# A change to a kernel

A Trainium2 kernel in raw Bass. Each change is traced through the code before it is run; then its result is given, and at the end why.

## The inputs

From the reference program:

~~~python
D_MODEL = 1024
BATCH = 1
SEQ = 256
DEPTH = 2
GRID_W = 64
CTX_LEN = 256
N_Q_HEADS = 8
N_KV_HEADS = 2
GQA_GROUP = N_Q_HEADS // N_KV_HEADS
HEAD_DIM = 64
WINDOW = 128
ATT_BLOCK = 128
ROPE_BASE = 10000.0
Q_DIM = N_Q_HEADS * HEAD_DIM
KV_DIM = N_KV_HEADS * HEAD_DIM
SG_GROUPS = 8
SG_HEAD = 64
SG_WIDTH = SG_GROUPS * SG_HEAD
SG_CHUNK = 128
EVEN_IN = Q_DIM + 2 * KV_DIM + 2 * SG_WIDTH
EVEN_MIX = Q_DIM + SG_WIDTH
CONV_WIDTH = D_MODEL
CONV_K = 3
N_GROUPS = 4
EXPERTS_PER_GROUP = 8
N_EXPERTS = N_GROUPS * EXPERTS_PER_GROUP
TOP_K_IN_GROUP = 2
EXPERT_HIDDEN = D_MODEL // 2
MOE_BLOCK = 128
N_EVEN = (DEPTH + 1) // 2
N_ODD = DEPTH // 2
EPS = 1e-6
NEG_INF = -1e30
FNET_GROUPS = 4
FNET_GROUP_DIM = 128
FNET_WIDTH = FNET_GROUPS * FNET_GROUP_DIM
NA_HEADS = 8
NA_HEAD_DIM = 64
NA_WIDTH = NA_HEADS * NA_HEAD_DIM
NA_KH = 8
NA_KW = 16
NA_SCALE = NA_HEAD_DIM ** -0.5
MLA_HEADS = 8
MLA_Q_LORA = 256
MLA_KV_LORA = 128
MLA_NOPE_DIM = 64
MLA_ROPE_DIM = 32
MLA_V_DIM = 64
def setup_inputs(seed=0):
    out = dict(first_inputs(seed))
    for name, value in second_inputs(seed + 1).items():
        if name != "x":
            out[name + "_2"] = value
    return out
def setup_inputs(seed=0):
    import zlib
    import numpy as np
    out = dict(_drawn_inputs(seed))
    spreads = {}
    factors = {'attn_sink': 8.0,
     'b_router_group': 8.0,
     'b_router_expert': 6.199,
     'c_ctx_2': 3.522,
     'ln_in_g_2': 2.775,
     'b_mod_2': 3.321,
     'mla_q_norm_g_2': 8.0,
     'mla_kv_norm_g_2': 8.0,
     'w_qr_2': 5.008,
     'na_rpb_2': 8.0}
    for name, (base, spread) in spreads.items():
        noise = np.random.default_rng([zlib.crc32(name.encode()), seed]).standard_normal(out[name].shape)
        drawn = base * np.exp(spread * noise) if base else spread * noise
        out[name] = jnp.asarray(drawn.astype(out[name].dtype))
    for name, factor in factors.items():
        out[name] = (out[name] * factor).astype(out[name].dtype)
    return out
~~~

## The kernel

This version passes the check below. Parts that the changes do not touch are left out, as marked.

~~~python
import math
from contextlib import ExitStack
import concourse.bass as bass
import numpy as np
from concourse import mybir
F32 = mybir.dt.float32
I32 = mybir.dt.int32
U32 = mybir.dt.uint32
ALU = mybir.AluOpType
ACT = mybir.ActivationFunctionType
AXX = mybir.AxisListType.X
P = 128
D = 1024
KD = D // P
T = 256
TB = T // P
# ... lines 17 to 58 left out
for _name, _n in STAGES:
    FIRST[_name] = _at
    _at += _n
STRIPS = _at
def places(stage, kind):
    return [FIRST[stage] + i for i, x in enumerate(ORDER.get(stage, "E" * dict(STAGES)[stage])) if x == kind]
MODS = [(FIRST["ada0a"] + i, 0, 4 * i, 2) for i in range(4)]
_sets = [(0, 16 + 4 * i, 1) for i in range(8)] + [(1, 4 * i, 1) for i in range(4)]
MODS += [(s, *x) for s, x in zip(places("even", "M"), _sets)]
ATT_MOD = len(MODS)
MODS += [(s, 2, 4 * i, 2) for i, s in enumerate(places("even_att", "E"))]
EVEN_OUT_MOD = len(MODS)
MODS += [(s, *x) for s, x in zip(places("even_out", "M"), _sets[9:])]
_sets = [(1, 16 + 4 * i, 1) for i in range(8)] + [(2, 24 + 4 * i, 2) for i in range(6)]
ROUTE_MOD = {0: len(MODS)}
MODS += [(s, *x) for s, x in zip(places("route0", "M"), _sets)]
ODD_MOD = len(MODS)
MODS += [(s, *x) for s, x in zip(places("odd", "M"), _sets[5:9] + [(3, 4 * i, 2) for i in range(4)])]
ROUTE_MOD[1] = len(MODS)
MODS += [(s, *x) for s, x in zip(places("route1", "M"), _sets[9:])]
LATE_MOD = len(MODS)
MGROUPS = [(0, 4), (4, 9), (ATT_MOD, 6), (EVEN_OUT_MOD, 3), (ROUTE_MOD[0], 5), (ODD_MOD, 8), (ROUTE_MOD[1], 5)]
MGROUPS += [(LATE_MOD + a, n) for a, n in ((0, 3), (3, 3), (6, 2))]
MGROUP = {a + i: (g, i) for g, (a, n) in enumerate(MGROUPS) for i in range(n)}
_late = [s for stage in ("l0_ffn", "l1_ffn") for s in places(stage, "M")]
MODS += [(s, 3, 16 + 4 * i, 1) for i, s in enumerate(_late)]
BLOCKS = [0, 2, 3, 1] + list(range(4, UNITS))
def units():
    out, done = [], 0
    for b in BLOCKS:
        hot = b < HOT // 2
        n, c = (2, HOT_C) if hot else (4, COLD_C)
        out.append((2 * b if hot else 4 * b - HOT, n, c, done))
        done += n
    return out
CONTEXT_STEPS = {
    "in_a": 1, "in_b": 1, "in_c": 1, "in_d": 1, "in_e": 1, "d0": 1, "a1": 3, "b1": 7, "c1": 3, "d1": 3,
    "a2": 1, "b2": 2, "c2": 2, "d2": 2, "a3": 1, "b3": 1, "c3": 1, "d3": 2, "a4": 5, "b4": 2, "c4": 6, "d4": 4,
    "a5": 5, "b5": 4, "c5": 4, "d5": 4, "a6": 2, "b6": 2, "c6": 2, "d6": 2, "a7": 2, "b7": 2, "c7": 2, "d7": 2, "a8": 2, "b8": 2,
    "c8": 2, "d8": 3, "n1_1b": 1, "a9": 2, "b9": 2, "c9": 2, "d9": 1,
    "a10": 1, "b10": 2, "c10": 2, "d10": 4, "a11": 4, "b11": 1, "c11": 2, "d11": 4, "a12": 1, "b12": 1,
    "d12": 1, "a13": 4, "b13": 2, "c13": 2, "d13": 4, "a14": 4, "b14": 2, "c14": 2, "d14": 4, "a15": 3,
    "b15": 1, "c15": 2, "d15": 3, "a16": 3, "b16": 1, "c16": 2, "d16": 2, "a17": 2, "b17": 2, "c17": 2,
    "d17": 5, "final_b": 1, "final_c": 9,
}
HALF = T // 2
EARLY = 2
def lin_order():
    one = lambda name, who, a=0: [(name, a + j, w) for j, w in enumerate(who)]
    out = one("even_q", "DDDD") + one("even_k", "D") + one("even_v", "D") + one("even_rope", "DDDDD")
    out += one("even_u", "AAAA") + one("even_z", "AA") + one("even_gate", "DD") + one("even_out", "D" * KD)
    out += one("route0", "D") + one("turn0", "AAAA") + one("rank0", "D") + one("rows0", "DD")
# ... lines 111 to 118 stand in the diff
        out += one(f"mk{l}", "A" * 8) + one(f"mv{l}", "A" * TB)
        out += [x for x in merge if x not in early] + one(f"out{l}", "D" * KD) + one(f"up{l}", "DD" * UPS)
        out += one(f"down{l}", "D" * KD)
    return out
GROUP, LAST, TAKER, TAKEN = {}, {}, [], []
for _name, _j, _w in lin_order():
    GROUP[_name, _j] = LAST[_name] = len(TAKER)
    TAKER.append(_w)
    TAKEN.append(TAKER.count(_w))
LIN_BANKS = 4
NORMS = ["n1_0", "n2_0", "n1_1", "n2_1", "final", "ln_in",
         "cq0", "ckv0", "ln1_0", "ln2_0", "cq1", "ckv1", "ln1_1", "ln2_1"]
SHIFTED = ("ln1_0", "ln2_0", "ln1_1", "ln2_1")
SHIFT_BY = 4
NCHUNK = {n: 2 if n[:2] == "cq" else 1 if n[:3] == "ckv" else KD for n in NORMS}
NBASE, NMEAN, NSTAT, NOUT, NMID, NXC = {}, {}, {}, {}, {}, {}
_b = _m = _o = _d = _x = _s = 0
for _n in NORMS:
    NBASE[_n], NSTAT[_n], NMEAN[_n], NOUT[_n], NMID[_n], NXC[_n] = _b, _s, _m, _o, _d, _x
    _b += 0 if _n in SHIFTED else NCHUNK[_n]
    _d += 0 if _n == "final" else NCHUNK[_n]
    _s += _n != "final"
    if _n == "ln_in":
        _m += 1
        _x += KD
    if _n[:2] in ("n1", "n2") or _n == "ln2_1":
        _o += KD
ATT, _u = {}, 0
for _n, _q in [(n, 2) for n in ("even", "na0", "mla0", "na1", "mla1")]:
    ATT[_n] = (_q, _u)
    _u += _q * HEADS
PAIR_HEADS = (0, 1, 4, 5)
def side_order():
    out = []
    out += [(("mean", "in"), "D"), (("var", "in"), "A")]
    run = lambda name, who: [((name, j), w) for j, w in enumerate(who)]
    def attend(name, n):
        seq = []
        for t in range(n + 3):
            seq += [(("s", name, t), "A")] if t < n else []
            seq += [(("pv", name, t - 3), "D")] if t >= 3 else []
            seq += [(("turn", name, t - 2), "A")] if 2 <= t < n + 2 else []
        return seq
    out += run("f", "DD") + run("dft", "AAAA") + run("idft", "DDDD") + run("nq", "DDDD") + run("nk", "AAAA") + run("nv", "AA")
    out += attend("na", 8) + run("low", "DDDD") + [(("var", "cq"), "A"), (("var", "ckv"), "A")] + run("mv", "DD")
    for hg in range(2):
        for h in range(4 * hg, 4 * hg + 4):
            out += [(("mq", h), "A"), (("mk", h), "A")]
        out += attend(f"mla{hg}", 4)
    for i in range(3 * KD):
        out += [(("gate", i), "A"), (("branch", i), "D")]
    out += run("out", "D" * KD) + [(("mean", "ln1"), "D"), (("var", "ln1"), "A")]
    for j in range(KF):
        out += [(("ffg", j), "A"), (("ffu", j), "D")]
    return out + run("down", "D" * KD) + [(("mean", "ln2"), "D"), (("var", "ln2"), "A")] + run("nk1", "AAAA") + run("low1", "DD") \
        + [(("var", "ckv1"), "A")] + run("nv1", "AA") \
        + run("mk1", "AAAA") + run("mv1", "DD")
# ... lines 176 to 236 left out
TC, N_TC = columns([("dft", TB * T), ("cd", P), ("sd", P), ("cos", T), ("sin", T)])
def build_program(nc, stream, par, tab_a, tab_b, wsp_d, xt, ctx2t, out):
    with ExitStack() as ctx:
# ... lines 240 to 245 left out
        A = sb("A", [P, KD, 2 * T])
# ... lines 247 to 249 left out
        MODP = sb("MODP", [P, 2, NMOD, 2])
        GSC = sb("GSC", [P, 5, KD])
        SILC = sb("SILC", [P, 2, KD, 58])
        FG = sb("FG", [P, KD, 2])
        FB = sb("FB", [P, KD, 2])
        EPS = sb("EPS", [P, 3])
        OPEN = sb("OPEN", [P, 1])
        MX = sb("MX", [P, 2, HEADS])
        NM = sb("NM", [P, 2, HEADS])
        SM = sb("SM", [P, 2, HEADS])
        ES = sb("ES", [P, 2, HEADS])
        BN = sb("BN", [P, TB, 10])
        FLAG = sb("FLAG", [P, 2], I32)
        ORDI = sb("ORDI", [P, 2, EXPERTS], I32)
        SMX, SNM, SSM = sb("SMX", [P, 2]), sb("SNM", [P, 2, 2]), sb("SSM", [P, 2, 2])
        work = sb("work", [P, 17152])
        spill = nc.dram_tensor("spill", (P, 2 * 5120), F32, kind="Internal").ap()
        bank = [ctx.enter_context(nc.psum_tensor(f"bank{i}", [P, 512], F32)) for i in range(8)]
        def par_(name, a=0, n=None):
            o, full = PAR[name]
            return par_sb[:, o + a:o + (full if n is None else a + n)]
        def tab(where, name, a=0, n=None):
            o, full = where[name]
            return tab_sb[:, o + a:o + (full if n is None else a + n)]
        def cut(v, shape):
            if len(shape) == 2:
                v = v.rearrange("p (a b) -> p a b", b=shape[1])
            if len(shape) == 3:
                v = v.rearrange("p (a b c) -> p a b c", b=shape[1], c=shape[2])
            return v
        def wk(at, *shape):
            return cut(work[:, at:at + int(np.prod(shape))], shape)
        def tk(at, *shape):
            return cut(tab_sb[:, at:at + int(np.prod(shape))], shape)
        ident, ones, before = par_("ident"), par_("ones"), par_("before")
        SQ, MEAN, RSTD, RSTD2 = wk(15360, 2, 512), wk(16128, T), wk(16896, T), wk(14336, 2 * T)
        QRAW, QK, KV_K = wk(0, 5, T), wk(1280, 5, T), wk(2560, 2 * T)
        V1, U1, Z1 = wk(3072, 4, P), wk(3584, 4, T), wk(4608, TB, 512)
        PR1, PT1 = wk(5632, 3, 512), wk(7168, 2, 512)
        CAT, WSP, TMP1 = wk(8704, KD, T), wk(10752, HEADS, P), wk(11776, 2, T)
        HT, SIL, HE = wk(0, TB, D), wk(2048, HID), wk(2560, 4, P)
        GE, SPT, SPT2, ROWS = wk(3072, TB, P), wk(3328, T), wk(3584, T), wk(3840, 4, T)
        HTOK_O, GW_O = wk(3840, HID), wk(4352, TB, P)
        G3, DIAG = wk(3328, EXPERTS, EXPERTS), [wk(3840, 4, P), wk(3328, 4, P)]
        RK, MM, GG = wk(4864, TB, 34), wk(4932, TB, 34), wk(5000, TB, 34)
        LG, GL8, MX8, V8 = wk(5068, TB, ROUTES), wk(5140, TB, 8), wk(5156, TB, 8), wk(5172, TB, 8)
        IX8, IE8 = wk(5188, TB, 8).bitcast(U32), wk(5204, TB, 8).bitcast(U32)
        IXF, IEF = wk(5220, TB, 8), wk(5236, TB, 8)
        SML = wk(5252, TB, 16)
        GM, ME, O0, O1 = wk(5284, TB, 32), wk(5348, TB, 32), wk(5412, TB, 32), wk(5476, TB, 32)
        MS, CMAX = wk(5540, 32), wk(5572, 1)
        KEY, POS, CAP, BASE, ORD = (wk(5576 + 32 * i, 32) for i in range(5))
        Z, SC, SU = wk(5736, TB, 32), wk(5800, TB, 2), wk(5804, TB, 2)
        XG = lambda k: A[:, k, 0:P]
# ... lines 304 to 310 stand in the diff
        LOW = YB[2]
        PR2, PT2 = wk(12288, 3, 512), wk(14336, 2, 512)
        XSUM = wk(15616, T)
        GAINS = lambda k: tk(1280 + P * k, P) if k < KD - 1 else wk(15616, P)
        MG, SG = wk(0, KD, T), wk(14336, 2, 512)
        GATED, BRANCH = [wk(at, 4, P) for at in (5120, 5632)], [wk(at, 4, P) for at in (15360, 15872)]
        HB, HBT = wk(0, KF, T), wk(5632, PAIR, 4, P)
        GATE, UP, PARTS, PSUM2 = wk(11264, 4, P), wk(11776, 4, P), tk(1280, 6, P), tk(2048, P)
        pieces = lambda at: wk(at, 2, T)
        WSUM = [[pieces(at) for at in (13312, 13824, 14336)], [pieces(at) for at in (14848, 12288, 12800)],
                [pieces(14848), A[:, 0:2, 0:T], A[:, 2:4, 0:T]],
                [pieces(at) for at in (2048, 2560, 3072)], [pieces(at) for at in (3584, 4096, 4608)]]
        RT = wk(12288, 2, 512)
        SGE = wk(16384, EARLY, T)
        QT = wk(12288, 2, T)
        SHIFT, SQSUM, DEV2 = wk(12544, T), wk(13056, T), wk(16384, T)
        MROW = [wk(at, 512) for at in (8704, 9216, 0, 512, 9984, 4224, 15360, 16384, 13824, 16384)]
        MOD_BANK = (4, 6, 2, 5, 4, 6, 5, 4, 4, 4)
        cring = wk(5888, QRING, QTILES * P)
        cXS, cSQS, cMEAN, cRSTD = (wk(9984 + T * i, T) for i in range(4))
        SUMS = dict.fromkeys(("ln1", "ln2"), (cXS, cSQS, cMEAN, cRSTD, wk(11008, KD, T)))
        SUMS["in"] = (*(wk(12288 + T * i, T) for i in range(4)), wk(13312, KD, T))
        cSB = wk(10240, 2, T)
        cPR = [wk(at, 2, T) for at in (16384, 15360, 15872)]
        cRT = wk(16384, 2, T)
        S0 = 11008
        cSQ = wk(S0, KD, T)
        cFT, cFU, cTAB = wk(S0, TB, 512), wk(S0 + 1024, 4, T), wk(S0 + 3072, 768)
        cNQ, cNK, cV = wk(S0, 4, T), wk(S0 + 1024, 4, T), wk(S0 + 2048, TB, 512)
        cPT = wk(S0 + 3072, 4, P)
        cLOW, cLSQ, cV2, cPT2 = wk(S0, 4, T), wk(S0 + 1024, 3, T), wk(S0 + 1024, TB, 512), wk(S0 + 2048, 4, P)
        cV3 = wk(S0 + 3072, TB, 512)
        cY0, cY1, cY2 = tk(0, 4, T), [wk(S0 + 3584, 2, T), tk(1024, 2, T)], wk(S0 + 2560, 4, T)
        cMG, cSG = wk(S0, KD, T), wk(S0 + 2048, 2, T)
        cHB = lambda j: wk(S0 + T * j, T) if j < 17 else tk(T * (j - 17), T)
        cX, cA = X[:, :, T:2 * T], A[:, :, T:2 * T]
        par_in, x_in, taba_in, tabb_in, wsp_in = (sem(n) for n in ("par_in", "x_in", "taba_in", "tabb_in", "wsp_in"))
        ctx2_in, out_sent = sem("ctx2_in"), sem("out_sent")
        strip_in = [[sem(f"strip{h}_in{i}") for i in range(RING)] for h in "ab"]
        strip_used = sem("strip_used")
        silc_ready, eps_ready = sem("silc_ready"), sem("eps_ready")
        lin_ready = sem("lin_ready")
        taken = {"D": sem("taken_by_vector"), "A": sem("taken_by_scalar")}
        sum_ready, xc_ready, sq_ready, sq_used = (sem(n) for n in ("sum_ready", "xc_ready", "sq_ready", "sq_used"))
        mid_ready, norm_out, std_ready = (sem(n) for n in ("mid_ready", "norm_out", "std_ready"))
        xsum_ready, x_done, a_again = (sem(n) for n in ("xsum_ready", "x_done", "a_again"))
        square_made, square_added, var_ready = sem("square_made"), sem("square_added"), sem("var_ready")
        mod_taken, silc_zero, mod_done = sem("mod_taken"), sem("silc_zero"), sem("mod_done")
        mod_raw, mod_copied = sem("mod_raw"), sem("mod_copied")
        wsum_ready, wsum_used, wsum_last = sem("wsum_ready"), sem("wsum_used"), sem("wsum_last")
        ffn_scalar, ffn_vector = sem("ffn_scalar"), sem("ffn_vector")
        at_s, at_nm, at_p, at_t, at_ptc = (sem(n) for n in ("at_s", "at_nm", "at_p", "at_t", "at_ptc"))
        at_pn, at_pv, at_y, at_es = (sem(n) for n in ("at_pn", "at_pv", "at_y", "at_es"))
# ... lines 364 to 380 left out
        c_taken = {"D": sem("c_taken_by_vector"), "A": sem("c_taken_by_scalar")}
# ... lines 382 to 390 left out
        def last_taken(eng, stage):
            end = LAST[stage]
            for w in "DA":
                n = TAKER[:end + 1].count(w)
                if n:
                    eng.wait_ge(taken[w], n)
        def wait_taken(eng, stage, j):
            g = GROUP[stage, j]
            eng.wait_ge(taken[TAKER[g]], TAKEN[g])
# ... lines 400 to 524 left out
        def _(pool):
# ... lines 526 to 538 left out
            for l in range(2):
                saved = spill[:, 5120 * l:5120 * l + 5120]
                pool.wait_ge(c_spilled, 16 * 9)
                last_taken(pool, f"idft{l}")
# ... lines 543 to 557 left out
        def _(pe):
# ... lines 559 to 565 left out
            def tile(stage, n, width=1):
                at = n % TILES
                v = strip(places(stage, "E")[n // TILES], 2 * at // TILES)
                return v[:, at * P:(at + width) * P]
# ... lines 570 to 577 left out
            def group(stage, j):
                g = GROUP[stage, j]
                if g >= LIN_BANKS:
                    pe.wait_ge(taken[TAKER[g - LIN_BANKS]], TAKEN[g - LIN_BANKS])
                return bank[g % LIN_BANKS]
            def linear(stage, j, n, lhs, rhs, K, at=0, rows=P, wait=None):
                b = group(stage, j)
                for k in range(K):
                    if wait:
                        wait(k)
                    m = mm(b[0:rows, at:at + n], lhs(k), rhs(k), k == 0, k == K - 1, tells=k == K - 1)
                m.then_inc(lin_ready, 1)
# ... lines 590 to 601 left out
            def context():
# ... lines 603 to 655 left out
                for g in range(4):
                    for blk in range(TB):
                        wait_ctx(pe, "f", blk)
                    clinear(("dft", g), T, lambda k: cFT[:, k, g * P:(g + 1) * P], lambda k: cTAB[:, k * T:(k + 1) * T], TB)
                    yield
                for g in range(4):
                    wait_ctx(pe, "dft", g)
                    two_parts(cgroup("idft", g), lambda k: cTAB[:, 512 + k * P:512 + (k + 1) * P], cFU[:, g, :]).then_inc(c_lin, 1)
                    yield
                wait_ctx(pe, "idft", 3)
                for name, at in (("nq", 32), ("nk", 64)):
# ... lines 667 to 670 left out
                for blk in range(TB):
                    clinear(("nv", blk), 512, lambda k: cA[:, k, blk * P:(blk + 1) * P], lambda k: ctile("l0_na", 96 + 4 * k, 4), KD,
# ... lines 673 to 699 left out
                wait_ctx(pe, "nq", 3)
                wait_ctx(pe, "nv", 1)
# ... lines 702 to 813 left out
            def mod_rows(n):
                st, which, _, _ = MODS[n]
                g, i = MGROUP[n]
                b, s, last = bank[MOD_BANK[g]], 26 - 2 * i, i == MGROUPS[g][1] - 1
                for k in range(KD):
                    q = 32 * (k % 4)
                    m = mm(b[q:q + 32, :], SILC[:, which // 2, k, s:s + 32], strip(st, k // 4)[:, k * 512:(k + 1) * 512],
# ... lines 821 to 972 left out
            for j in range(4):
                linear("even_q", j, T, lambda k: tile("even", j * KD + k), lambda k: A[:, k, 0:T], KD,
# ... lines 975 to 978 left out
            linear("even_k", 0, 2 * T, lambda k: tile("even", 32 + k), lambda k: A[:, k, :], KD)
# ... lines 980 to 986 left out
            for j in range(5):
                wait_taken(pe, "even_k" if j == 4 else "even_q", 0 if j == 4 else j)
                linear("even_rope", j, T, lambda k: tab(TA, "swap"), lambda k: QRAW[:, j, :], 1)
            beside("in_a")
            for j in range(4):
                linear("even_u", j, T, lambda k: tile("even", 48 + j * KD + k), lambda k: A[:, k, 0:T], KD)
# ... lines 993 to 997 left out
            for blk in range(TB):
                linear("even_z", blk, 512, lambda k: A[:, k, blk * P:(blk + 1) * P],
# ... lines 1000 to 1025 left out
            for j in range(KD):
                linear("even_out", j, T, lambda k: tile("even_out", j * KD + k), lambda k: CAT[:, k, :], KD)
# ... lines 1028 to 1203 left out
                    if u == 1:
                        pe.wait_ge(mod_taken, 10 if l else 6)
                    unit(l, u)
                pe.wait_ge(route_made, flagged(l))
                full = pe.value_load(FLAG[0:1, l:l + 1], min_val=0, max_val=1)
                unit(l, UNITS - 1)
                assert not any(s is strip_used for s, _ in owed)
                from_bb[l] = nc.cur_bb
                pe.br_cond(full > 0, f"general{l}", f"after_moe{l}")
                nc.switch_bb(f"after_moe{l}")
            from_bb = {}
            def general(l):
                nc.switch_bb(f"general{l}", parent=from_bb[l])
                first = FIRST[f"moe{l}"]
                pe.wait_ge(res_added, 4 * UNITS * (l + 1))
                with pe.Fori(0, PASSES - 1) as p:
                    over_pass(over[l], p, first,
                              lambda i, j: pe.wait_ge(over_in[l][j], p * (16 * PAIRS) + i * 16 + 16), over_used[l])
                pe.wait_ge(over[l]["res_added"], 70 * (PASSES - 1))
                pe.br(f"after_moe{l}")
            moe(0)
            beside("n1_1")
            norm("n1_1", T)
            beside("n1_1b")
            for j in range(3 * KD):
                linear("odd_in", j, T, lambda k: tile("odd", j * KD + k), lambda k: A[:, k, 0:T], KD,
                       wait=normed("n1_1") if j == 0 else None)
                if j % 4 == 3:
                    used()
                    at = (0, 1, 3, 5, 7, 8, 8)
                    for n in range(ODD_MOD + at[j // 4], ODD_MOD + at[j // 4 + 1]):
                        mod_rows(n)
                    beside(f"odd{j}")
            mod_columns(5)
            pe.wait_ge(cv_ready, KD)
            for j in range(KD):
                linear("odd_out", j, T, lambda k: tile("odd", 192 + j * KD + k), lambda k: CV[:, k, :], KD)
                if j % 4 == 3:
                    used()
            norm("n2_1", T)
            wait_ctx(pe, "out", 3)
            route_mods(1, 0, 2)
            moe(1)
            final_sums()
            beside("final_b")
            base = NBASE["ln_in"]
            for k in range(KD):
                pe.wait_ge(sq_ready, base + k + 1)
                mm(bank[6][:, 0:T], ones, SQ[:, (base + k) % 2, 0:T], False, k == KD - 1, tells=True).then_inc(sq_used, 1)
            beside("final_c")
            assert next(thread, None) is None
            for l in range(2):
# ... lines 1256 to 1265 stand in the diff
                        wait_taken(pe, f"f{l}", blk)
                    linear(f"dft{l}", g, T, lambda k: FT[:, k, g * P:(g + 1) * P],
# ... lines 1268 to 1279 stand in the diff
                used()
                for blk in range(kw // P):
                    linear(f"nv{l}", blk, 512, lambda k: A[:, k, blk * P:(blk + 1) * P],
                           lambda k: tile(st, 96 + 4 * k, 4), KD)
                used()
                last_taken(pe, f"nv{l}")
                pe.wait_ge(c_back, 64 * l + 32)
                for h in range(2):
                    strip(FIRST[f"l{l}_bias"], h)
                attention(f"na{l}",
                          lambda h, b: NQ[64 * (h % 2):64 * (h % 2) + 64, h // 2, b * P:(b + 1) * P],
                          lambda h: NK[64 * (h % 2):64 * (h % 2) + 64, h // 2, :],
                          lambda kb, h: V2[:, kb, h * 64:(h + 1) * 64], PR2, PT2)
                used()
                st = f"l{l}_low"
                for j in range(4):
                    n = w if j < 2 else kw
                    linear(f"low{l}", j, n, lambda k: tile(st, j * KD + k), lambda k: A[:, k, 0:n], KD)
                used()
                pe.wait_ge(at_y, (ATT[f"na{l}"][1] // HEADS) + ATT[f"na{l}"][0])
                norm(f"cq{l}", w)
                linear(f"merge{l}", 0, w, lambda k: tile(f"l{l}_early", k), lambda k: A[:, k, 0:w], KD)
                norm(f"ckv{l}", kw)
                linear(f"merge{l}", 2, w, lambda k: tile(f"l{l}_early", KD + k), lambda k: A[:, k, 0:w], KD)
                used()
                pe.wait_ge(mid_ready, NMID[f"ckv{l}"] + 1)
                st = f"l{l}_up"
                for j in range(8):
                    linear(f"mq{l}", j, w, lambda k: tile(st, 2 * j + k), lambda k: LOW[:, k, 0:w], 2)
                for j in range(8):
                    linear(f"mk{l}", j, kw, lambda k: tile(st, 16 + j), lambda k: LOW[:, 2, 0:kw], 1)
                for blk in range(kw // P):
                    linear(f"mv{l}", blk, 512, lambda k: LOW[:, 2, blk * P:(blk + 1) * P], lambda k: tile(st, 24, 4), 1)
                used()
                last_taken(pe, f"mv{l}")
                pe.wait_ge(rope_done, 5 + 9 * (l + 1))
                pe.wait_ge(kr_copied, l + 1)
                pe.wait_ge(c_back, 64 * l + 64)
                attention(f"mla{l}",
                          lambda h, b: A[0:MLA_ROWS, h, b * P:(b + 1) * P],
                          lambda h: MK[0:MLA_ROWS, h, :],
                          lambda kb, h: V2[:, kb, h * 64:(h + 1) * 64], PR2, PT2)
                pe.wait_ge(at_y, (ATT[f"mla{l}"][1] // HEADS) + ATT[f"mla{l}"][0])
                st = f"l{l}_merge"
                half = lambda v, k, c: v[:, k, c * HALF:(c + 1) * HALF]
                quad = lambda v: lambda t, i: half(v, 2 * t + i // 2, 2 + i % 2)
                for j in range(PLAIN):
                    b, gate, by = j % 3, (0, 0, 8, 24, 32, 48)[j], (0, 4, 16, 20, 40, 44)[j]
                    if j >= EARLY:
                        linear(f"merge{l}", 2 * j, w, lambda k: tile(st, gate + k), lambda k: A[:, k, 0:w], KD,
                               wait=(lambda k: pe.wait_ge(a_again, KD * l + k + 1)) if j == EARLY else None)
                    linear(f"merge{l}", 2 * j + 1, w, lambda k: tile(st, by + k), lambda k: YB[b][:, k, 0:w], 4)
# ... lines 1332 to 1342 left out
                for j in range(KD):
                    linear(f"out{l}", j, w, lambda k: tile(f"l{l}_out", j * KD + k), lambda k: MG[:, k, 0:w], KD,
# ... lines 1345 to 1350 left out
                st = f"l{l}_ffn"
# ... lines 1352 to 1387 left out
        def _(act):
            act.dma_start(par_sb[:, :], par).then_inc(par_in, 16)
            act.dma_start(X[:, :, :], xt).then_inc(x_in, 16)
            def take(stage, j, n, rows=P):
                g = GROUP[stage, j]
                act.wait_ge(lin_ready, g + 1)
                return bank[g % LIN_BANKS][0:rows, 0:n]
            def context():
# ... lines 1396 to 1420 left out
                for g in range(4):
                    act.activation(cFU[:, g, :], ctake("dft", g)[:, 0:T], ACT.Copy).then_inc(c_taken["A"], 1)
# ... lines 1423 to 1425 left out
                for j in range(4):
                    act.activation(cNK[:, j, :], ctake("nk", j)[:, 0:T], ACT.Copy).then_inc(c_taken["A"], 1)
                    yield
                for blk in range(TB):
                    act.activation(cV[:, blk, :], ctake("nv", blk), ACT.Copy).then_inc(c_taken["A"], 1)
                    if blk == 1:
                        wait_ctx(act, "nv", 1)
# ... lines 1433 to 1568 left out
            def copy_p1(l, stage, q):
                act.activation(PARTS[:, 3 * (q % 2), :], take(f"{stage}{l}", 2 * q, P), ACT.Copy).then_inc(ffn_scalar, 1)
# ... lines 1571 to 1644 left out
            for j in range(4):
                act.activation(U1[:, j, :], take("even_u", j, T), ACT.Gelu).then_inc(taken["A"], 1)
            for blk in range(TB):
                act.activation(Z1[:, blk, :], take("even_z", blk, 512), ACT.Gelu).then_inc(taken["A"], 1)
# ... lines 1649 to 1695 left out
            def moe(l):
                for j in range(4):
                    act.activation(HT[:, j // 2, (j % 2) * 512:(j % 2) * 512 + 512], take(f"turn{l}", j, 512), ACT.Copy)\
                       .then_inc(taken["A"], 1)
# ... lines 1700 to 1720 left out
            for j in range(3 * KD):
                c = j // 3
                if j % 3 < 2:
                    if c >= 2 and j % 3 == 0:
                        act.wait_ge(cv_ready, c - 1)
                    act.activation((BG, CG)[j % 3][:, c % 2, :], take("odd_in", j, T), ACT.Copy).then_inc(taken["A"], 1)
# ... lines 1727 to 1741 left out
            for l in range(2):
                w = kw = T
                for j in range(4):
                    act.activation(FU[:, j, :], take(f"dft{l}", j, T), ACT.Copy).then_inc(taken["A"], 1)
                last_taken(act, f"idft{l}")
                for j in range(4):
                    act.activation(NK[:, j, 0:kw], take(f"nk{l}", j, kw), ACT.Copy).then_inc(taken["A"], 1)
                for j in range(kw // P):
                    act.activation(V2[:, j, :], take(f"nv{l}", j, 512), ACT.Copy).then_inc(taken["A"], 1)
# ... lines 1751 to 1757 left out
                for j in range(EARLY):
                    act.activation(SGE[:, j, :], take(f"merge{l}", 2 * j, w), ACT.Sigmoid).then_inc(taken["A"], 1)
                for j in range(8):
                    act.activation(A[:, j, 0:w], take(f"mq{l}", j, w), ACT.Copy).then_inc(taken["A"], 1)
                for j in range(8):
                    act.activation(MK[0:64, j, 0:kw], take(f"mk{l}", j, kw, 64), ACT.Copy).then_inc(taken["A"], 1)
                for j in range(kw // P):
                    act.activation(V2[:, j, :], take(f"mv{l}", j, 512), ACT.Copy).then_inc(taken["A"], 1)
                attention(f"mla{l}", MLA_SCALE, PR2, PT2)
                act.wait_ge(at_y, (ATT[f"mla{l}"][1] // HEADS) + ATT[f"mla{l}"][0])
                for j in range(EARLY, PLAIN):
                    if j >= EARLY + 2:
                        wait_taken(act, f"merge{l}", 2 * (j - 2) + 1)
                    act.activation(SG[:, j % 2, 0:w], take(f"merge{l}", 2 * j, w), ACT.Sigmoid).then_inc(taken["A"], 1)
# ... lines 1772 to 1788 left out
        def _(dve):
# ... lines 1790 to 1794 left out
            def take(stage, j, n=None, rows=None):
                g = GROUP[stage, j]
                dve.wait_ge(lin_ready, g + 1)
                b = bank[g % LIN_BANKS]
                return b[:, 0:n] if n else b
# ... lines 1800 to 1806 left out
            def context():
# ... lines 1808 to 1817 left out
                def norm(name, g, b, shift, scale, l=0):
# ... lines 1819 to 1831 left out
                    one = MODP[:, l, scale:scale + KD, 1]
                    dve.tensor_tensor(FG[:, :, 1], one, par_(*g), ALU.mult)
                    link(dve.tensor_tensor(FB[:, :, 1], one, par_(*b), ALU.mult))
# ... lines 1835 to 1851 left out
                for g in range(4):
                    both_halves(cY0[:, g, :], ctake("idft", g)).then_inc(c_taken["D"], 1)
                    yield
                for j in range(4):
                    dve.tensor_scalar(cNQ[:, j, :], ctake("nq", j)[:, 0:T], 0.125, None, ALU.mult).then_inc(c_taken["D"], 1)
# ... lines 1857 to 1922 left out
                        dve.tensor_tensor(cMG[:, o, :], s, p, ALU.mult).then_inc(c_taken["D"], 1)
# ... lines 1924 to 1926 left out
                        dve.tensor_tensor(cMG[:, o, :], cMG[:, o, :], cRT[:, b % 2, :], ALU.add).then_inc(c_taken["D"], 1)
# ... lines 1928 to 1988 left out
            def fold(g, b, l, shift, scale):
                one = MODP[:, l, scale:scale + KD, 0]
                dve.tensor_tensor(FG[:, :, 0], one, par_(*g), ALU.mult)
                link(dve.tensor_tensor(FB[:, :, 0], one, par_(*b), ALU.mult))
# ... lines 1993 to 2111 left out
            def gather_parts(l, stage, q, C):
                name, part = f"{stage}{l}", PARTS[:, 3 * (q % 2):3 * (q % 2) + 3, :]
                low = take(name, 2 * q).rearrange("p (a b) -> p a b", b=P)
# ... lines 2115 to 2117 left out
                dve.tensor_tensor(C[:, 3, :], part[:, 2, :], low[:, 2, :], ALU.add).then_inc(taken["D"], 1)
                return part
            def gather_all(l, stage, q, C):
                part, name = gather_parts(l, stage, q, C), f"{stage}{l}"
                high = take(name, 2 * q + 1).rearrange("p (a b) -> p a b", b=P)
                dve.tensor_tensor(C[:, 0:3, :], part, high[:, 0:3, :], ALU.add).then_inc(taken["D"], 1)
# ... lines 2124 to 2137 left out
            def residual(stage, j, n, gate):
                dve.scalar_tensor_tensor(X[:, j, 0:n], take(stage, j, n), gate, X[:, j, 0:n], ALU.mult, ALU.add)\
                   .then_inc(taken["D"], 1)
# ... lines 2141 to 2152 left out
            for j in range(4):
                dve.tensor_scalar(QRAW[:, j, :], take("even_q", j, T), 0.125, None, ALU.mult).then_inc(taken["D"], 1)
            dve.tensor_copy(QRAW[:, 4, :], take("even_k", 0)[:, 0:T])
            dve.tensor_copy(KV_K[:, T:2 * T], take("even_k", 0)[:, T:2 * T]).then_inc(taken["D"], 1)
            dve.tensor_copy(V1.rearrange("p a b -> p (a b)"), take("even_v", 0)[:, :]).then_inc(taken["D"], 1)
            wait_taken(dve, "even_v", 0)
            dve.wait_ge(taba_in, 16)
            for j in range(5):
                o = QK[:, j, :] if j < 4 else KV_K[:, 0:T]
                dve.tensor_tensor(TMP1[:, j % 2, :], take("even_rope", j, T), tab(TA, "sin"), ALU.mult).then_inc(taken["D"], 1)
# ... lines 2163 to 2177 left out
            dve.wait_ge(taken["A"], TAKEN[GROUP["even_u", 3]])
            for n in range(TB):
                b = take("even_gate", n)
# ... lines 2181 to 2183 left out
                i.then_inc(taken["D"], 1)
                dve.wait_ge(taken["D"], TAKEN[GROUP["even_gate", n]])
# ... lines 2186 to 2272 left out
            def moe(l):
                g2 = lambda c: MOD[:, l, 40 + c, 0:1]
                big = -NEG
                lg = take(f"route{l}", 0, TB * ROUTES)
# ... lines 2277 to 2280 left out
                dve.tensor_tensor(LG, lg.rearrange("p (a b) -> p a b", a=TB),
                                  par_("rbias", l * ROUTES, ROUTES).unsqueeze(1).broadcast_to([P, TB, ROUTES]), ALU.add)\
                   .then_inc(taken["D"], 1)
# ... lines 2284 to 2325 left out
                r = take(f"rank{l}", 0)
                dve.tensor_copy(RK[:, :, 0:32], r[:, 0:64].rearrange("p (a b) -> p a b", a=TB))
                dve.tensor_copy(MS, r[:, 64:96]).then_inc(taken["D"], 1)
# ... lines 2329 to 2370 left out
                for j in range(2):
                    b = take(f"rows{l}", j)
                    dve.tensor_copy(ROWS[:, 2 * j:2 * j + 2, :].rearrange("p a b -> p (a b)"), b[:, :]).then_inc(taken["D"], 1)
# ... lines 2374 to 2412 left out
            for c in range(KD):
# ... lines 2414 to 2416 left out
                dve.tensor_tensor(y[:, 1:T + 1], CG[:, c % 2, :], take("odd_in", 3 * c + 2, T), ALU.mult)\
                   .then_inc(taken["D"], 1)
# ... lines 2419 to 2455 left out
            def outer_pairs(l, name, gate, ahead, fold_in):
# ... lines 2457 to 2496 left out
                        for k in (1, 2, 3):
                            add_square(i, k)
                    if UPS + 3 * q + 4 < UPS + DOWNS:
                        sum_weights(l, MB + UPS + 3 * q + 4)
                part = gather_parts(l, "down", 3, GATE)
                wait_taken(dve, f"down{l}", 6)
                j, k = KD - 2, KD - 1
                add = lambda to, c, by: dve.scalar_tensor_tensor(to, by, g_(c), to, ALU.mult, ALU.add)
                flat = lambda v: v.rearrange("p a b -> p (a b)")
                add(X[:, k, HALF:T], k, GATE[:, 3, :]).then_inc(ffn_vector, 1)
                add(X[:, j, 0:T], j, flat(part[:, 0:2, :]))
                link(add(X[:, k, 0:HALF], k, part[:, 2, :]))
                high = take(f"down{l}", 7)
                add(X[:, j, 0:T], j, high[:, 0:T]).then_inc(ffn_vector, 1)
                add(X[:, k, 0:HALF], k, high[:, T:T + HALF]).then_inc(taken["D"], 1)
                wait_taken(dve, f"down{l}", 7)
            def outer(l, name, stage, gate, ahead=None, fold_in=None):
                i = SHIFTED.index(name)
                for j in range(KD):
                    if ahead and j == 5:
                        ahead()
                    if j == SHIFT_BY:
                        dve.wait_ge(sum_ready, 3 * i + 2)
                        link(dve.tensor_scalar(SHIFT, bank[6][:, 0:T], 1.0 / (SHIFT_BY * P), None, ALU.mult))
                        for k in range(SHIFT_BY, KD):
                            m = dve.scalar_tensor_tensor(X[:, k, 0:T], X[:, k, 0:T], ALPHA, SHIFT, ALU.mult, ALU.subtract)
                        link(m)
                        for k in range(SHIFT_BY):
                            dve.tensor_tensor(X[:, k, 0:T], X[:, k, 0:T], SHIFT, ALU.subtract).then_inc(xc_ready, 1)
                    if j == KD - 1 and fold_in:
                        fold(*fold_in)
                    p, g = take(stage, j, T), MODP[:, l, gate + j, 0:1]
                    if j < SHIFT_BY:
                        link(dve.tensor_scalar(RT[:, j % 2, 0:T], p, g, None, ALU.mult))
                        dve.scalar_tensor_tensor(X[:, j, 0:T], X[:, j, 0:T], ALPHA, RT[:, j % 2, 0:T], ALU.mult, ALU.add)\
                           .then_inc(taken["D"], 1)
                    else:
                        dve.scalar_tensor_tensor(X[:, j, 0:T], p, g, X[:, j, 0:T], ALU.mult, ALU.add).then_inc(taken["D"], 1)
                    if j < SHIFT_BY and j:
                        wait_taken(dve, stage, j)
                        m = dve.tensor_tensor(XSUM, X[:, 0, 0:T] if j == 1 else XSUM, X[:, j, 0:T], ALU.add)
                        if j == SHIFT_BY - 1:
                            m.then_inc(xsum_ready, 1)
                        else:
                            link(m)
                    if j in (SHIFT_BY + 1, SHIFT_BY + 2):
                        wait_taken(dve, stage, j)
                        m = dve.tensor_tensor(XSUM, X[:, SHIFT_BY, 0:T] if j == SHIFT_BY + 1 else XSUM, X[:, j, 0:T], ALU.add)
                        if j == KD - 2:
                            m.then_inc(xsum_ready, 1)
                        else:
                            link(m)
                    for k in {SHIFT_BY: (1, 2, 3), SHIFT_BY + 1: (4,), KD - 2: (5, 6)}.get(j, ()):
# ... lines 2550 to 2567 stand in the diff
                attention(f"na{l}", 1.0, PR2, lambda b: YB[1][:, :, b * P:(b + 1) * P],
                          bias=lambda h, b: ring[:, at % RING, (h * TB + b) * T:(h * TB + b + 1) * T])
                for j in range(4):
                    n = w if j < 2 else kw
                    dve.tensor_copy(LOW[:, j, 0:n], take(f"low{l}", j, n)).then_inc(taken["D"], 1)
                wait_taken(dve, f"low{l}", 3)
                norm(f"cq{l}", w, lambda k: LOW[:, k, 0:w], lambda k: LOW[:, k, 0:w],
                     [(0, w, lambda k: par_("gq", l * 2 + k, 1))])
                norm(f"ckv{l}", kw, lambda k: LOW[:, 2, 0:kw], lambda k: LOW[:, 2, 0:kw],
                     [(0, kw, lambda k: par_("gkv", l, 1))])
                rot, far = slice(64, 96), slice(96, 128)
                cos, sin = tab(TC, "cos")[rot, :], tab(TC, "sin")[far, :]
                dve.wait_ge(tabb_in, 16)
                dve.tensor_tensor(QT[rot, 0, :], LOW[far, 3, 0:T], sin, ALU.mult)
                link(dve.tensor_tensor(LOW[rot, 3, 0:T], LOW[rot, 3, 0:T], cos, ALU.mult))
                dve.tensor_tensor(LOW[rot, 3, 0:T], LOW[rot, 3, 0:T], QT[rot, 0, :], ALU.add).then_inc(rope_done, 1)
                dve.wait_ge(rope_done, 5 + 9 * l + 1)
                for j in range(8):
                    wait_taken(dve, f"mq{l}", j)
                    dve.tensor_tensor(QT[rot, j % 2, :], A[far, j, 0:T], sin, ALU.mult)
                    link(dve.tensor_tensor(A[rot, j, 0:T], A[rot, j, 0:T], cos, ALU.mult))
                    dve.tensor_tensor(A[rot, j, 0:T], A[rot, j, 0:T], QT[rot, j % 2, :], ALU.add).then_inc(rope_done, 1)
                attention(f"mla{l}", MLA_SCALE, PR2, lambda b: YB[2][:, :, b * P:(b + 1) * P])
                modulate(l, 0, 8, w)
                for o in range(2):
                    for b in range(3):
                        j = (o * 3 + b) * 2
                        wait_taken(dve, f"merge{l}", j)
                        s = SG[:, (o * 3 + b) % 2, 0:w] if o * 3 + b >= EARLY else SGE[:, b, 0:w]
                        if b == 0:
                            dve.tensor_tensor(MG[:, o, 0:w], s, take(f"merge{l}", j + 1, w), ALU.mult).then_inc(taken["D"], 1)
                        else:
                            link(dve.tensor_tensor(RT[:, b % 2, 0:w], s, take(f"merge{l}", j + 1, w), ALU.mult))
                            wait_taken(dve, f"merge{l}", j - 1)
                            dve.tensor_tensor(MG[:, o, 0:w], MG[:, o, 0:w], RT[:, b % 2, 0:w], ALU.add)\
                               .then_inc(taken["D"], 1)
                        if j < 10:
                            sum_quad((YB[0], A[:, 0:4, :], A[:, 4:8, :], YB[1], YB[2])[j // 2]).then_inc(ffn_vector, 1)
                        if j >= 8:
                            sum_weights(l, j // 2 - 4)
                for x, (kind, c) in enumerate(MERGES):
                    gather_all(l, "merge", PLAIN + x, (GATED if kind == "G" else BRANCH)[c % 2])
                    if x + 2 < MB:
                        sum_weights(l, x + 2)
                    if x % 2:
                        combine(l, c)
                outer(l, f"ln1_{l}", f"out{l}", 16, lambda: sum_weights(l, MB), (("ln1_g", l * KD, KD), ("ln1_b", l * KD, KD), l, 24, 32))
                spread(f"ln1_{l}", lambda k: dve.tensor_tensor(X[:, k, 0:T], X[:, k, 0:T], RSTD[:, 0:T], ALU.mult))
                sum_inputs(l)
                sum_weights(l, MB + 1)
                for q in range(UPS):
                    gather_all(l, "up", q, UP if q % 2 else GATE)
                    sum_weights(l, MB + q + 2)
# ... lines 2621 to 2648 left out
def _fm(w):
    K, N = w.shape
    return w.reshape(K // P, P, N // P, P).transpose(2, 0, 1, 3).reshape(-1, P, P)
def _tm(w):
    K, N = w.shape
# ... lines 2654 to 2665 left out
def lay_out(I):
# ... lines 2667 to 2697 left out
    for l in range(2):
        w = I["w_in_2"][l]
        o = np.cumsum([0, 512, 512, 512, 512, 256, 128, 32])
        f, nq, nk, nv, cq, ckv, kr = (w[:, o[i]:o[i + 1]] for i in range(7))
        g = w[:, o[7]:]
        put(f"l{l}_na", [_tm(f), _fm(nq), _fm(nk), _tm(nv)])
# ... lines 2704 to 2785 left out
    q(tc, TC, "dft", np.concatenate([np.cos(a)[:, :HALF + 1], np.sin(a)[:, 1:HALF]], 1).reshape(TB, P, T).transpose(1, 0, 2))
# ... lines 2787 to 2807 left out
~~~

## The check

Each version is built for the chip and then run in the instruction-level simulator with its race detector on. The run must end, and the outputs must be finite and agree with the reference within bounds. A version can fail by a data race, a semaphore race, a deadlock, NaN or inf, wrong values, a read of memory that it has not written, or a refusal by the build. The simulator fills memory that was never written with NaN and refuses most reads of bytes that still belong to an earlier tile.

## Change 1, to the kernel above

~~~diff
--- before.py
+++ after.py
@@ -111,8 +111,8 @@
     out += one("odd_in", "AAD" * KD) + one("odd_out", "D" * KD)
     out += one("route1", "D") + one("turn1", "AAAA") + one("rank1", "D") + one("rows1", "DD")
     for l in range(2):
-        out += one(f"f{l}", "DD") + one(f"dft{l}", "AAAA") + one(f"idft{l}", "DDDD")
-        out += one(f"nq{l}", "DDDD") + one(f"nk{l}", "AAAA") + one(f"nv{l}", "A" * TB)
+        out += one(f"f{l}", "DD") + one(f"nq{l}", "D") + one(f"dft{l}", "AAAA") + one(f"nq{l}", "D", 1) + one(f"idft{l}", "DDDD")
+        out += one(f"nq{l}", "DD", 2) + one(f"nk{l}", "AAAA") + one(f"nv{l}", "A" * TB)
         merge = one(f"merge{l}", "AD" * PLAIN + "DD" * MB)
         early = [merge[2 * i] for i in range(EARLY)]
         out += one(f"low{l}", "DDDD") + early + one(f"mq{l}", "A" * 8)
@@ -304,7 +304,7 @@
         YP = lambda c: A[:, c, P:2 * P]
         BG, CG, YC = wk(0, 2, T), wk(512, 2, T), wk(1024, 2, T + 2)
         CV, CT = wk(1600, KD, T), wk(3648, 2, T)
-        FT, FU = wk(0, 4, 512), wk(2048, 4, T)
+        FT, FU = wk(8192, TB, 512), wk(9216, 4, T)
         NQ, NK, V2 = wk(0, 4, 512), wk(2048, 4, 512), wk(4096, 4, 512)
         MK = wk(0, KD, 512)
         YB = [wk(6144 + 2048 * b, 4, 512) for b in range(3)]
@@ -1256,10 +1256,12 @@
                 w = kw = T
                 modulated = lambda n: lambda k: pe.wait_ge(a_ready, KD * (2 * l + n) + k + 1)
                 st = f"l{l}_na"
+                query = lambda j: linear(f"nq{l}", j, w, lambda k: tile(st, 32 + j * KD + k), lambda k: A[:, k, 0:w], KD)
                 for blk in range(TB):
                     linear(f"f{l}", blk, 512, lambda k: A[:, k, blk * P:(blk + 1) * P], lambda k: tile(st, 4 * k, 4), KD,
                            wait=modulated(0) if blk == 0 else None)
                 used()
+                query(0)
                 pe.wait_ge(tabb_in, 16)
                 for g in range(4):
                     for blk in range(TB):
@@ -1268,12 +1270,13 @@
                            lambda k: tab(TC, "dft", k * T, T), TB)
                 if l:
                     mod_columns(8)
+                query(1)
                 for j in range(4):
                     wait_taken(pe, f"dft{l}", j)
                     two_parts(group(f"idft{l}", j), lambda k: tab(TC, "sd" if k else "cd"), FU[:, j, :]).then_inc(lin_ready, 1)
                 last_taken(pe, f"idft{l}")
-                for j in range(4):
-                    linear(f"nq{l}", j, w, lambda k: tile(st, 32 + j * KD + k), lambda k: A[:, k, 0:w], KD)
+                query(2)
+                query(3)
                 used()
                 for j in range(4):
                     linear(f"nk{l}", j, kw, lambda k: tile(st, 64 + j * KD + k), lambda k: A[:, k, 0:kw], KD)
@@ -2550,18 +2553,21 @@
                         add_square(i, k)
             for l in range(2):
                 w = kw = T
+                query = lambda j: dve.tensor_scalar(NQ[:, j, 0:w], take(f"nq{l}", j, w), 0.125, None, ALU.mult).then_inc(taken["D"], 1)
                 for j in range(TB):
                     dve.tensor_copy(FT[:, j, :], take(f"f{l}", j, 512)).then_inc(taken["D"], 1)
+                query(0)
                 if l:
                     dve.wait_ge(mod_raw, 9)
                     mod_copy(8)
+                query(1)
                 for j in range(4):
                     both_halves(YB[0][:, j, 0:T], take(f"idft{l}", j)).then_inc(taken["D"], 1)
                 if l:
                     take_mods(3, 28, 8, 0, 3)
                     plus_one(1, 28, 40, 1)
-                for j in range(4):
-                    dve.tensor_scalar(NQ[:, j, 0:w], take(f"nq{l}", j, w), 0.125, None, ALU.mult).then_inc(taken["D"], 1)
+                query(2)
+                query(3)
                 at = FIRST[f"l{l}_bias"]
                 for h in range(2):
                     dve.wait_ge(strip_in[h][at % RING], 16 * (at // RING + 1))
~~~

### Trace

1. Hunks in order, no judgement.
 - `lin_order`: each layer becomes f0 f1, nq0, dft0-3, nq1, idft0-3, nq2 nq3, nk, nv. It alters `GROUP`, `LAST`, `TAKEN` and banks 0-3.
 - `FT, FU` move from work columns 0 and 2048 to `wk(8192, TB, 512)` and `wk(9216, 4, T)`.
 - PE: `query(j)` holds the nq matmuls. query(0) comes before dft, query(1) after dft and `mod_columns(8)`, and 2 and 3 after `last_taken(pe, idft)`.
 - DVE: `query(j)` writes `NQ[:, j, 0:w]`. 0 comes after the FT copies, 1 after `mod_copy(8)`, and 2 and 3 after idft and `take_mods`.

2. Does each engine follow the new list? Number the layer from g=0: f0=0, f1=1, q0=2, d0-d3=3-6, q1=7, i0-i3=8-11, q2=12, q3=13, nk=14-17, nv=18-19. PE issues f, query(0), dft, query(1), idft, query(2), query(3), nk, nv: the same. The DVE entries are f0 f1 q0 q1 i0-i3 q2 q3, and the DVE code takes them in that order. ACT takes d0-d3, nk, nv. `one(f"nq{l}", "D", 1)` yields (nq,1), and `"DD", 2` yields 2 and 3, so no key is missing or doubled. This stretch of the layer still has 20 groups, so later indices keep their values, and LAST of nq stays at 13. `lin_ready` is incremented once per group in list order, so `lin_ready >= g+1` still means group g.

3. Bank reuse: group g waits for the taker of g-4 (from g=4 on, inside this stretch). d1 waits f0, d2 waits f1, d3 waits q0, q1 waits d0, i0 waits d1, i3 waits q1, q2 waits i0, nk0 waits i2. Every awaited take follows a matmul already issued. Banks count relative to the layer's first: q0 at +2 is refilled by d3 only after DVE's query(0) increment. No unordered PSUM pair appears here.

4. Could the new waits close a cycle, above all in layer 1? DVE: f0, f1, query(0), `wait_ge(mod_raw, 9)`, `mod_copy(8)`, query(1). PE: f, query(0), dft, `mod_columns(8)`, query(1). If `mod_columns` needs the copied rows, DVE needs only PE's query(0) first, and that precedes it. d3 needs q0 taken, which needs nothing from the mod path. mod group 8's raw rows come from `mod_rows` placed in FFN stages; that call site is left out, but neither its place nor the number 9 changes. DVE's `take_mods(3, 28, 8, ...)` stays after idft and PE's `mod_columns(8)` stays before idft. ACT's `last_taken(act, idft)` waits for D takes through index 11: f, q0, q1 and idft, all reachable without nk. PE's own `last_taken` needs the same takes. No cycle.

5. Does an early NQ write hit live bytes? NQ is `wk(0, 4, 512)`: q0 writes 0..256, q1 writes 512..768. Old FT rows 0 and 1 occupied 0..1024, which would clash with dft's reads, but FT is now 8192..9216. Prior users of 0..1024, such as HT or layer 0's HB, were already overwritten by the old FT copies after `lin_ready` of f. The new writes wait for a later group from the same engine, so they come no earlier.
 q2 and q3 write 1024..1280 and 1536..1792, still after idft.

6. The new FT/FU home, 8192..10240, is exactly YB[1] (6144 + 2048). YB[0] is 6144..8192, so the idft output written beside FU reads does not touch it. LOW = YB[2] starts at 10240. NK 2048..4096 and V2 4096..6144 are clear. When is YB[1] rewritten? In na attention, on DVE, from products PE issues after idft; PE passes `last_taken(pe, nv)` first, and matmuls complete in program order (the Trainium skill, "TensorE: Matmul & The Clock Gate").

7. Who holds 8192..10240 before layer 0? cring starts at 5888 and the next context buffer at 9984, so it may cover that range; FU[3] (9984..10240) equals cXS. Could a context reader still be running? PE reaches f0 after `assert next(thread, None) is None`, so all context matmuls precede f0, whose completion releases DVE's FT copy. DMA fills of the ring are consumed by those matmuls. DVE's context work precedes its f copies, and FU waits on dft, which waits on `taken` of f. The spill sources and context sum lines are left out; the printed buffers they could name sit at S0 = 11008 and above. The MoE buffers printed, the overflow pass's `HTOK_O` and `GW_O` among them, end near 5804.

8. Before layer 1: YB[1] was read by layer 0's merge matmuls and by DVE `sum_quad`. HB ends at 5632 if KF=22, and HBT starts at 5632 and may reach GATE at 11264, so FT may overlap HBT. HBT is an operand of down matmuls, which PE issues before layer 1's f0. FT's copy waits for f0. MROW[8] is 13824..14336 and MROW[9] 16384 up, apart. MROW[0], [1] and [4] overlap numerically but serve much earlier groups.

9. Pool's restore of context keys waits `last_taken(pool, idft{l})`. That now also counts q0 and q1, both harmless. Its destinations are left out, but `c_back` 64*l+32 gates na attention, where the T: halves of NK and V2 are what is missing; neither meets FT/FU, and idft is over anyway. The NQ halves being written are not restore targets before na attention on any printed line.

10. Strips: f uses tiles 0..31 and nq 32..63. `used()` follows f and then query(3), so the nq strip is released only after its last read, and the count of calls is unchanged. An owed increment can ride on query(0)'s first matmul, after f in order. The dft in between reads `tab(TC, ...)`, guarded by `tabb_in`, not the strip. The body of `used` is left out.

11. Readiness and legality: query(0) reads A after f blk 0 waited on all eight `a_ready` steps. The `tensor_scalar` reads one PSUM operand and writes fp32 SBUF as before. Are NQ writes visible to na attention? `last_taken(pe, nv)` counts D through q3. FT shrinks from 4 rows to TB=2 and only `range(TB)` is indexed. Ends: 8192+1024=9216, 9216+1024=10240, inside 17152.

12. Weighing: orders agree on PE, DVE and ACT, each bank wait points backward, and the buffer clash that early NQ would cause is removed by the move. The riskiest access is the FT/FU write into the old cring and HBT bytes. It is closed by `dve.wait_ge(lin_ready, g + 1)` on f0, behind all earlier PE reads. The remaining doubt lies in unseen users of 8192..10240. The forecast is a pass.

Verdict before the run: it passes the check (chance of passing: 87 in 100).

### Result

The version passed the check.

## Why change 1 passed

A near version deadlocked:

~~~text
DeadlockException: Deadlock detected!
simulate(): machine quiescent with 52 timeline(s) still parked — deadlock:
  core 0 I-12906: parked on SemWait { wait: SyncWait { sync_type: semaphore, id: 142, ant_name: Some("mod_copied"), wait_mode: sem_ge_imm, wait_value: Some(9), wait_reg: None }, receive_overhead_ns: 29 }
  core 0 I-17382: parked on SemWait { wait: SyncWait { sync_type: semaphore, id: 123, ant_name: Some("taken_by_vector"), wait_mode: sem_ge_imm, wait_value: Some(169), wait_reg: None }, receive_overhead_ns: 4 }
[cut]
~~~

From that version to this one:

~~~diff
--- before.py
+++ after.py
@@ -2558,8 +2558,8 @@
                     dve.tensor_copy(FT[:, j, :], take(f"f{l}", j, 512)).then_inc(taken["D"], 1)
                 query(0)
-                query(1)
                 if l:
                     dve.wait_ge(mod_raw, 9)
                     mod_copy(8)
+                query(1)
                 for j in range(4):
                     both_halves(YB[0][:, j, 0:T], take(f"idft{l}", j)).then_inc(taken["D"], 1)
~~~

The place easiest to break is layer 1, where the early queries cross the modulation hand-over. PE issues `mod_columns(8)` and then `query(1)`. The vector engine must therefore publish the copied rows before it waits for the second query: `dve.wait_ge(mod_raw, 9)`, `mod_copy(8)`, then `query(1)`, whose `take` waits on `lin_ready`. The placement of `mod_copy(8)` ahead of `query(1)` keeps this right.

The near version had the vector `query(1)` first. Its `take(f"nq{l}", 1, w)` needs the `lin_ready` increment of a matmul that PE issues only after `mod_columns(8)`. PE in turn needs the copy that stands behind that take in the vector queue. The message fits: I-12906 is parked on `mod_copied` at 9, likely PE inside `mod_columns(8)`, whose body is left out. I-17382 waits for `taken_by_vector` at 169, likely a later consumer of vector takes; its engine is not named, and the vector engine's own wait is not among the lines shown.

The deciding rule comes from the code: each engine's waits stand in its program order, so at crossed hand-overs two engines must not each wait for something the other publishes only after its own blocked wait. Layer 0 has no such pair, because both sides sit under `if l:`. The bank waits all point to groups already issued.

On a chip. No chip run of this version is shown, and a pass in the simulator leaves that open.

The trace in hindsight. The forecast was right. Step 4 decided it: it walked the vector order through `mod_copy(8)` and `query(1)` against PE's `mod_columns(8)`, the exact pair the near version crossed. Step 5 rightly saw that early NQ writes at 0 to 256 and 512 to 768 would meet the old FT.

Step 7 is false in "the printed buffers they could name sit at S0 = 11008 and above": `SUMS` names `cXS`, `cSQS`, `cMEAN` and `cRSTD`, which occupy 9984 to 11008.

Steps 7 to 10 rested partly on left-out lines: the extents of `cring` and `HBT`, the restore targets and the body of `used`. The pass settles, for this simulated run, the doubt about unseen users of 8192 to 10240.

To carry over. When a take is moved earlier across a hand-over between two engines, list the waits and increments of both engines in program order and check that neither waits for something the other publishes only after its own blocked wait, including in the layer where the conditional block runs.
